# A change to a kernel

A Trainium2 kernel in raw Bass. Each change is traced through the code before it is run; then its result is given, and at the end why.

## The inputs

From the reference program:

~~~python
D_MODEL = 1024
BATCH = 1
SEQ = 256
DEPTH = 2
N_MIXERS = 2
N_A_LAYERS = (DEPTH + N_MIXERS - 1) // N_MIXERS
N_B_LAYERS = DEPTH // N_MIXERS
ATTN_HEAD_DIM = 128
ATTN_HEADS = D_MODEL // ATTN_HEAD_DIM
MOBA_BLOCK = 256
MOBA_TOPK = 3
Q_CHUNK = 128
ROPE_THETA = 10000.0
SSM_EXPAND = 2
SSM_D_INNER = SSM_EXPAND * D_MODEL
SSM_HEAD_DIM = 64
SSM_HEADS = SSM_D_INNER // SSM_HEAD_DIM
SSM_GROUPS = 8
SSM_HEADS_PER_GROUP = SSM_HEADS // SSM_GROUPS
SSM_STATE = 128
SSM_CONV = 4
SSM_CHUNK = 128
SSM_CONV_DIM = SSM_D_INNER + 2 * SSM_GROUPS * SSM_STATE
SSM_IN_DIM = SSM_D_INNER + SSM_CONV_DIM + SSM_HEADS
D_FF = 2816
EPS = 1e-6
DEPTH_2 = 1
HG_HEADS = 8
HG_DK = 128
HG_DV = D_MODEL // HG_HEADS
HG_CHUNK = 64
RET_HEADS = 8
RET_DV = D_MODEL // RET_HEADS
RET_DK = RET_DV // 2
RET_CHUNK = 128
ROPE_BASE = 10000.0
HG_Q = HG_HEADS * HG_DK
HG_V = HG_HEADS * HG_DV
RET_Q = RET_HEADS * RET_DK
RET_V = RET_HEADS * RET_DV
D_IN = sum(SPLITS)
_drawn_inputs = setup_inputs
def setup_inputs(seed=0):
    out = dict(first_inputs(seed))
    for name, value in second_inputs(seed + 1).items():
        if name != "x":
            out[name + "_2"] = value
    return out
def setup_inputs(seed=0):
    import zlib
    import numpy as np
    out = dict(_drawn_inputs(seed))
    spreads = {}
    factors = {'attn_q_norm': 4.641,
     'attn_k_norm': 5.414,
     'ssm_conv_b': 3.041,
     'norm_g_2': 6.492,
     'b_ada_2': 6.115,
     'hg_lb_logits_2': 8.0,
     'hg_norm_g_2': 8.0,
     'ret_norm_g_2': 8.0}
    for name, (base, spread) in spreads.items():
        noise = np.random.default_rng([zlib.crc32(name.encode()), seed]).standard_normal(out[name].shape)
        drawn = base * np.exp(spread * noise) if base else spread * noise
        out[name] = __import__('jax').numpy.asarray(drawn.astype(out[name].dtype))
    for name, factor in factors.items():
        out[name] = (out[name] * factor).astype(out[name].dtype)
    return out
~~~

## The kernel

This version passes the check below. Parts that the changes do not touch are left out, as marked.

~~~python
from contextlib import ExitStack
import numpy as np
import concourse.bass as bass
from concourse import mybir
F32 = mybir.dt.float32
R32 = mybir.dt.float32r
I32 = mybir.dt.int32
U32 = mybir.dt.uint32
ALU = mybir.AluOpType
ACT = mybir.ActivationFunctionType
X_AXIS = mybir.AxisListType.X
P = 128
SEQ = 256
TT = SEQ // P
D = 1024
KD = D // P
FF = 2816
FC = 256
NFC = FF // FC
EPS = 1e-6
HEADS = 8
HD = 128
SCALE = HD ** -0.5
# ... lines 24 to 27 left out
SH = 32
HPG = SH // GROUPS
# ... lines 30 to 35 left out
HG_C = 64
LEVELS = 6
RH = 8
RDK = 64
# ... lines 40 to 81 left out
    keep = np.broadcast_to((np.arange(SEQ) % HG_C != 0) * 1.0, (P, SEQ))
# ... lines 83 to 98 left out
FFNS = ("ffn1_0", "ffn2_0", "ffn1_1", "ffn2_1")
FIRST_UNIT, UNITS = {}, 0
# ... lines 101 to 105 left out
def build(nc, w, out):
    with ExitStack() as ctx:
        sems = {}
        def sem(name):
            if name not in sems:
                sems[name] = ctx.enter_context(nc.semaphore(name))
            return sems[name]
        counts = {}
        def in_order(engine, name):
            def order(*instructions):
                for i in instructions:
                    i.then_inc(sem(name), 1)
                counts[name] = counts.get(name, 0) + len(instructions)
                engine.wait_ge(sem(name), counts[name])
            return order
        top = [-(-nc.sbuf_base // 64) * 64]
        def at(offset, name, shape, dt=F32):
# ... lines 123 to 126 left out
        def keep(name, shape, dt=F32):
            t, top[0] = at(top[0], name, shape, dt)
            return t
# ... lines 130 to 137 left out
        hT_hi, hT_lo = hT[:, :, 0, :], hT[:, :, 1, :]
# ... lines 139 to 149 left out
        sumsq = keep("sumsq", [P, 2, TT])
        meansq = keep("meansq", [P, TT])
        rstd = keep("rstd", [P, TT])
        half_rstd_and_use = keep("half_rstd_and_use", [P, TT + 1])
        half_rstd, table_use = half_rstd_and_use[:, 0:TT], half_rstd_and_use[:, TT:TT + 1]
        neg_half = keep("neg_half", [P, 2 * SH])
        gate2 = keep("gate2", [P, D])
# ... lines 157 to 162 stand in the diff
            a, n = FIRST[name]
            return const1[:, a:a + n]
        ident, ones = c1("ident"), c1("ones")
# ... lines 166 to 177 left out
        xn = norm("xn", [P, TT, D])
        ffn, _ = region(WORK + 7 * 8192)
        hidT = ffn("hidT", [P, 2, SEQ])
        hidT_parts = ((hidT_hi, hidT_lo), (ffn("odd_hidT_hi", [P, 2, SEQ], R32), ffn("odd_hidT_lo", [P, 2, SEQ], R32)))
# ... lines 182 to 188 left out
        late, _ = region(late_start)
# ... lines 190 to 221 left out
        xT = r("xT", [P, 2, 4, SEQ])
# ... lines 223 to 239 left out
        for zone in ("exp", "pair", "query", "key", "sum", "value", "ret_qk", "ret_v", "out_gate"):
            second[zone] = r_end[0]
            r_end[0] += 8192
        second["att"] = ffn_tiles
        def zoned(zone, name, shape, dt=F32, offset=0):
# ... lines 245 to 250 stand in the diff
        hg_q = zoned("query", "hg_q", [P, HEADS, SEQ])
        hg_k = zoned("key", "hg_k", [P, HEADS, SEQ])
        hg_b = zoned("sum", "hg_b", [P, HEADS, SEQ])
        hg_v = zoned("value", "hg_v", [P, TT, D])
        hg_joint = zoned("att", "hg_joint", [P, HEADS * TT, 2 * HG_C])
# ... lines 256 to 280 left out
        lb_top = r("lb_top", [P, HEADS])
        lb_e = r("lb_e", [P, 2, HEADS])
        hg_last = r("hg_last", [P, HEADS, SEQ // HG_C])
# ... lines 284 to 290 stand in the diff
        def halves_of(name, k0, n0, width=512):
            src = w[name][0].rearrange("(k p) n -> p k n", p=P)
# ... lines 293 to 301 left out
        def split_hi(act, unit, step=0, per=0):
# ... lines 303 to 306 left out
            if unit >= SLOTS:
                act.wait_ge(sem("unit_used"), n - (SLOTS - 1))
# ... lines 309 to 311 left out
            act.activation(to, src, ACT.Copy).then_inc(sem("hi_ready"), 1)
        def split_lo(dve, unit, step=0, per=0):
            if unit >= UNITS:
                return
            n, slot, _ = place(unit, step, per)
            dve.wait_ge(sem("hi_ready"), n + 1)
            to, src, hi = w_lo[:, slot, :], raw[:, slot, :], w_hi[:, slot, :]
            if unit == FIRST_UNIT["ssm_dt"]:
                to = step_weights(w_hi, slot)[:, :, SH:2 * SH]
                src, hi = (step_weights(part, slot)[:, :, 0:SH] for part in (raw, w_hi))
            dve.tensor_tensor(to, src, hi.bitcast(F32), ALU.subtract).then_inc(sem("lo_ready"), 1)
# ... lines 323 to 340 left out
        def linear_unit(pe, unit, k0, tiles, a_hi, a_lo, banks, ready=None):
# ... lines 342 to 357 left out
            m.then_inc(sem("unit_used"), 1)
# ... lines 359 to 368 left out
                m.then_inc(sem("unit_used" if t else first_done), 1)
        def turned_chunk(pe, unit, banks, ready=None, between=None):
            for j in range(2):
                hi, lo = use_unit(pe, unit + j)
# ... lines 373 to 389 left out
                m.then_inc(sem("unit_used"), 1)
# ... lines 391 to 395 left out
        def joint_chunk(pe, unit, banks, ready=None):
            for j in range(2):
                hi, lo = use_unit(pe, unit + j)
# ... lines 399 to 405 left out
                for kk in range(4):
                    k = 4 * j + kk
                    for c, b in enumerate(banks):
                        m = pe.matmul(psum[:, b, 0:SEQ], lo[:, kk, c * P:(c + 1) * P], hT_hi[:, k, :], start=False,
# ... lines 410 to 426 stand in the diff
                act.activation(xn[:, t, cs], x[:, t, cs], ACT.Square, scale=D ** -0.5, accum_out=sumsq[:, h, t:t + 1])\
                   .then_inc(sem("sumsq"), 1)
# ... lines 429 to 438 stand in the diff
                squares(act, n)
# ... lines 440 to 451 stand in the diff
        def rstd_count(n, t=0):
# ... lines 453 to 465 stand in the diff
            order(pool.tensor_scalar(meansq[:, :], sumsq[:, 0, :], 1.0, EPS, ALU.mult, ALU.add))
            pool.wait_ge(sem("sumsq"), 4 * (n + 1))
            order(pool.tensor_tensor(meansq[:, :], meansq[:, :], sumsq[:, 1, :], ALU.add))
            pool.tensor_tensor(rstd[:, :], meansq[:, :], neg_half[:, 0:TT], ALU.pow).then_inc(sem("rstd"), 1)
        def ffn_norm_pool(pool, n):
# ... lines 471 to 482 stand in the diff
                for unit in early:
                    split_lo(dve, unit)
                if not all_first:
                    hT_lo_tiles(dve, n, gain, range(4, KD))
            for unit in late:
# ... lines 488 to 500 stand in the diff
                return
            for k in range(KD):
                for t in range(TT):
                    if k % 4 == 0:
                        if n:
                            pe.wait_ge(sem("x_added"), 4 * (n - 1) + 2 * (k // 4) + t + 1)
                        else:
                            pe.wait_ge(sem("x_in"), 16 * TT)
                    m = pe.transpose(turned_x(n, k)[:, t * P:(t + 1) * P],
# ... lines 510 to 515 stand in the diff
            return u0, u0 + 2, u0 + 4, u0 + 3 * TAIL - 2
        def ffn_sp(sp, f, names, layer):
            first, second_, loop, last = ffn_units(f)
# ... lines 519 to 552 left out
        def ffn_pe(pe, f, n, before_last=None):
            done = NFC * FFNS.index(f)
            first, second_, loop, last = ffn_units(f)
            def gate_and_up(u, c, parity, step=0, per=0, ready=False):
                banks = pair_banks(parity)
                for j in range(2):
                    n_, slot, _ = place(u + j, step, per)
                    hi, lo = (part[:, slot, :].rearrange("p (k n) -> p k n", k=4) for part in (w_hi, w_lo))
# ... lines 561 to 567 left out
                            pe.wait_ge(sem("hT_hi"), KD * n + k + 1)
# ... lines 569 to 584 left out
                    m.then_inc(sem("unit_used"), 1)
            def banks_free(c):
                pe.wait_ge(sem("ffn_hid"), done + c - 1)
            def down(u, c, parity, step=0, per=0, start=False):
                n_, slot, _ = place(u, step, per)
                pe.wait_ge(sem("lo_ready"), n_ + 1)
                pe.wait_ge(sem("ffn_hidT"), done + c + 1)
                hi, lo = (part[:, slot, :].rearrange("p (k n) -> p k n", k=2) for part in (w_hi, w_lo))
                for k in range(2):
                    for t in range(TT):
                        a, b = (part[:, k, t * P:(t + 1) * P] for part in hidT_parts[parity])
                        for h in range(2):
                            to, cs = psum[:, 4 + 2 * t + h, :], slice(512 * h, 512 * h + 512)
                            pe.matmul(to, a, hi[:, k, cs], start=start and k == 0, stop=False)
                            pe.matmul(to, a, lo[:, k, cs], start=False, stop=False)
                            m = pe.matmul(to, b, hi[:, k, cs], start=False, stop=False)
                m.then_inc(sem("unit_used"), 1)
            def last_down(u, c):
# ... lines 603 to 618 stand in the diff
            gate_and_up(loop, 2, 0)
# ... lines 620 to 630 left out
            gate_and_up(last, TAIL, TAIL % 2)
            down(last + 2, TAIL - 2, TAIL % 2)
            down(last + 3, TAIL - 1, (TAIL - 1) % 2)
            if before_last:
# ... lines 635 to 641 stand in the diff
                act.wait_ge(sem("unit_used"), place(u + 1, step, per)[0] + 1)
                act.wait_ge(sem("ffn_hid"), done + c)
                for t in range(TT):
                    act.activation(silu_g[:, t, :], psum[:, pair_banks(parity)[t], 0:FC], ACT.Silu,
                                   scale=rstd[:, t:t + 1]).then_inc(sem("ffn_silu"), 1)
            def hidden_hi(c, parity):
                act.wait_ge(sem("ffn_turned"), len(BLOCKS) * (done + c + 1))
                act.activation(hidT_parts[parity][0][:, :, :], hidT[:, :, :], ACT.Copy).then_inc(sem("ffn_hidT_hi"), 1)
            split_hi(act, first + SLOTS)
            act.wait_ge(sem("rstd"), rstd_count(n))
            silu(first, 0, 0)
            split_hi(act, first + 1 + SLOTS)
            split_hi(act, second_ + SLOTS)
            hidden_hi(0, 0)
            silu(second_, 1, 1)
            split_hi(act, second_ + 1 + SLOTS)
            def chunk(u, c, parity, step=0, per=0):
                split_hi(act, u + SLOTS, step, per)
                hidden_hi(c - 1, 1 - parity)
                silu(u, c, parity, step, per)
                split_hi(act, u + 1 + SLOTS, step, per)
                split_hi(act, u + 2 + SLOTS, step, per)
            with act.Fori(0, TAIL // 2 - 1) as s:
                for i in range(2):
                    chunk(loop + 3 * i, 2 * s + 2 + i, i, s, 6)
            split_hi(act, last + SLOTS)
# ... lines 668 to 673 stand in the diff
            split_hi(act, last + 3 + SLOTS)
        def ffn_dve(dve, f, before_last=None, ada=None):
            done = NFC * FFNS.index(f)
            first, second_, loop, last = ffn_units(f)
            def times_gate(c, parity):
                dve.wait_ge(sem("ffn_silu"), TT * (done + c + 1))
                dve.wait_ge(sem("ffn_turned"), len(BLOCKS) * (done + c))
# ... lines 681 to 683 left out
            def turn(c):
                dve.wait_ge(sem("ffn_hid"), done + c + 1)
                dve.wait_ge(sem("ffn_hidT"), done + c)
# ... lines 687 to 691 left out
            def hidden_lo(c, parity):
                dve.wait_ge(sem("ffn_hidT_hi"), done + c + 1)
                hi, lo = hidT_parts[parity]
# ... lines 695 to 726 left out
            split_lo(dve, last + 1 + SLOTS)
            hidden_lo(TAIL, TAIL % 2)
            split_lo(dve, last + 2 + SLOTS)
# ... lines 730 to 744 stand in the diff
        def load_rows(engine, names, landed):
# ... lines 746 to 752 left out
        def start_pool(pool):
            pool.memset(neg_half[:, :], -0.5).then_inc(sem("neg_half"), 1)
            pool.wait_ge(sem("neg_half"), 1)
# ... lines 756 to 783 left out
        ADA_PIECES = 3
        ADA_ORDER = [(k, piece) for k in range(KD) for piece in range(ADA_PIECES)]
# ... lines 786 to 793 left out
                    pool.wait_ge(sem("ada"), ADA_PIECES * (k - 1))
# ... lines 795 to 800 left out
                dve.wait_ge(sem("ada"), ADA_PIECES * (k - 1) + piece + 1)
# ... lines 802 to 804 left out
                                     ALU.mult, ALU.add).then_inc(sem("ada"), 1)
# ... lines 806 to 853 left out
        def start_dve(dve):
# ... lines 855 to 859 left out
            def first_lo(k):
# ... lines 861 to 865 left out
                part = dve.tensor_tensor(w_lo[:, 0, cs], raw[:, 0, cs], w_hi[:, 0, cs].bitcast(F32), ALU.subtract)
                if k == 3:
                    part.then_inc(sem("lo_ready"), 1)
# ... lines 869 to 878 left out
        def rope_tables_dve(dve):
            dve.wait_ge(sem("trig"), 1)
            sin, cos = trig[:, 0, :, :], trig[:, 1, :, :]
            for g, name in enumerate(("q", "k")):
                for part, half, table, sign, h in (("cos", 0, cos, 1.0, 0), ("cos", 1, cos, 1.0, 1),
                                                   ("sin", 0, sin, -1.0, 1), ("sin", 1, sin, 1.0, 0)):
                    gain = gains[:, g:g + 1, h * HALF:(h + 1) * HALF].broadcast_to([P, TT, HALF])
                    dve.scalar_tensor_tensor(rope_c[name, part][:, :, half, :], table, sign, gain, ALU.mult, ALU.mult)\
# ... lines 887 to 912 stand in the diff
            return ap.rearrange("p t (h d) -> p t h d", d=HD)
        QKV_COLUMNS = (0, D, 512, D + 512, 2 * D, 2 * D + 512)
# ... lines 915 to 933 left out
        def attn_pe(pe):
# ... lines 935 to 945 left out
            def wo_tile(j, k, ts=range(TT), high=True, low=True):
                n = BY_ROWS[j][1]
                pe.wait_ge(sem("lo_ready" if low else "hi_ready"), u + j + 1)
                hi, lo = (part[:, (u + j) % SLOTS, :].rearrange("p (k n) -> p k n", k=4) for part in (w_hi, w_lo))
# ... lines 950 to 960 left out
                    m.then_inc(sem("unit_used" if t else "out_part"), 1)
# ... lines 962 to 1014 left out
            act.wait_ge(sem("rstd"), rstd_count(1))
# ... lines 1016 to 1020 left out
                    act.wait_ge(sem("unit_used"), u + i + 1)
# ... lines 1022 to 1066 left out
                act.wait_ge(sem("bias"), h + 1)
# ... lines 1068 to 1117 left out
            dve.wait_ge(sem("unit_used"), u + 3)
# ... lines 1119 to 1121 left out
                    dve.wait_ge(sem("unit_used"), u + 4)
# ... lines 1123 to 1161 left out
                   .then_inc(sem("bias"), 1)
# ... lines 1163 to 1182 left out
                dve.wait_ge(sem("unit_used"), u + units * (h + 1))
# ... lines 1184 to 1186 left out
        def add_half(dve, h, banks, ts=range(TT)):
            cs = slice(512 * h, 512 * h + 512)
            for t in ts:
                dve.tensor_tensor(x[:, t, cs], psum[:, banks[t], :], x[:, t, cs], ALU.add).then_inc(sem("x_added"), 1)
# ... lines 1191 to 1205 left out
        def ssm_sp(sp):
# ... lines 1207 to 1213 left out
            for i, (h, q) in enumerate(OUT_UNITS):
                u = FIRST_UNIT["ssm_out"] + i
                load_unit(sp, u, [(raw_unit(u % SLOTS)[:, k:k + 2, :], src)
# ... lines 1217 to 1224 stand in the diff
                slot = FIRST_UNIT["ssm_dt"] % SLOTS
                for k in range(KD):
                    m = pe.matmul(psum[:, 6, :], w_hi[:, slot, 2 * SH * k:2 * SH * k + P], hT[:, k, :, :], start=k == 0,
                                  stop=k == KD - 1)
                m.then_inc(sem("unit_used"), 1)
            def turn_steps():
                pe.wait_ge(sem("head_rows"), 1)
                pe.wait_ge(sem("step_parts"), 1)
                for t in range(TT):
                    for part in range(2):
                        at_ = part * SEQ + t * P
                        m = pe.matmul(psum[:, 7, (3 + t) * SH:(4 + t) * SH], step_rows[:, at_:at_ + P], fold[:, :],
                                      start=part == 0, stop=part == 1)
                m.then_inc(sem("dt_turned"), 1)
            for c in range(CHUNKS):
                if c == DT_CHUNK:
# ... lines 1241 to 1246 stand in the diff
                if 1 <= c <= X_CHUNKS:
                    ssm_turn(pe, c - 1)
# ... lines 1249 to 1258 left out
            def z_unit(j):
# ... lines 1260 to 1264 left out
                hi, lo = use_unit(pe, FIRST_UNIT["ssm_z"] + j)
# ... lines 1266 to 1272 left out
                m.then_inc(sem("unit_used"), 1)
# ... lines 1274 to 1345 left out
                act.wait_ge(sem("unit_used"), FIRST_UNIT["ssm_z"] + 2 * q + 2)
# ... lines 1347 to 1359 left out
                    act.wait_ge(sem("unit_used"), FIRST_UNIT["ssm_dt"] + 1)
# ... lines 1361 to 1375 left out
                act.wait_ge(sem("unit_used"), u + 2)
# ... lines 1377 to 1522 left out
            group_rstd(2)
            group_rstd(3)
# ... lines 1525 to 1533 stand in the diff
            def differences(i):
                g, t = divmod(i, TT)
# ... lines 1536 to 1538 left out
                for hh in range(HPG):
                    h = HPG * g + hh
                    dve.scalar_tensor_tensor(cum(i)[:, hh, :], cum(i)[:, hh, :],
                                             per_token["a_sum"][:, t, h:h + 1], c1("causal_t"),
                                             ALU.subtract, ALU.add).then_inc(sem("ssm_diff"), 1)
# ... lines 1544 to 1657 left out
            dve.wait_ge(sem("unit_used"), u + 6)
# ... lines 1659 to 1662 left out
                    dve.wait_ge(sem("unit_used"), u + 8)
# ... lines 1664 to 1670 left out
        NT = len(TURNED)
# ... lines 1672 to 1678 left out
        def second_sp(sp):
# ... lines 1680 to 1687 left out
            sp.dma_start(out[0, 0:P, :], xn[:, 0, :]).then_inc(sem("stored"), 16)
            sp.wait_ge(sem("final_1"), 1)
            sp.dma_start(out[0, P:SEQ, D // 2:D], xn[:, 1, D // 2:D]).then_inc(sem("stored"), 16)
# ... lines 1691 to 1697 stand in the diff
                for k in range(4 * half, 4 * half + 4):
# ... lines 1699 to 1706 left out
            for i in range(TICKS):
# ... lines 1708 to 1710 left out
                hi, lo = use_unit(pe, u + 2 * NT + i)
# ... lines 1712 to 1721 left out
                m.then_inc(sem("unit_used"), 1)
# ... lines 1723 to 1734 left out
        def first_rows_of_out2(pe, unit, n, turn_m):
            hi, lo = use_unit(pe, unit)
# ... lines 1737 to 1752 left out
            m.then_inc(sem("unit_used"), 1)
# ... lines 1754 to 1764 left out
                    m.then_inc(sem("unit_used" if t and cs.stop == 512 else "down_part"), 1)
# ... lines 1766 to 1772 left out
        def second_pe_tick(pe, i):
# ... lines 1774 to 1826 left out
            if i == RET_SCORES:
                pe.wait_ge(sem("ret_T"), 4)
                for n in range(RH * TT):
                    j, odd, t = n // 4, n // 2 % 2, n % 2
                    rows, ts = slice(odd * RDK, (odd + 1) * RDK), slice(t * P, (t + 1) * P)
                    at_ = j % 2 * SEQ + t * P
# ... lines 1833 to 1867 left out
        def second_act(act):
# ... lines 1869 to 1890 stand in the diff
                n0, b = CHUNKS2[c], pair_banks(c)[0]
                src = psum[:, b:b + 2, :]
                cs = slice(n0 % D, n0 % D + 512)
                if n0 < HG_Z:
                    act.activation(hg_v[:, :, cs], src, ACT.Copy).then_inc(sem("in2_out"), 1)
                elif n0 < RQ:
                    act.activation(gate_a[:, :, cs], src, ACT.Silu).then_inc(sem("in2_out"), 1)
                elif n0 < RV:
                    act.activation(ret_qk[:, :, (n0 - RQ) // 512, :], src, ACT.Copy).then_inc(sem("in2_out"), 1)
                elif n0 < RZ:
                    act.activation(ret_v[:, :, cs], src, ACT.Copy).then_inc(sem("in2_out"), 1)
# ... lines 1902 to 1909 left out
            for c in range(NT):
                split_hi(act, u + 2 * c + SLOTS)
                act.wait_ge(sem("unit_used"), u + 2 * c + 2)
                act.activation(joint_out(c), joint_half(c, 1), ACT.Copy).then_inc(sem("in2_low"), 1)
# ... lines 1914 to 1939 left out
                act.wait_ge(sem("rstd"), rstd_count(7, t))
# ... lines 1941 to 2056 left out
            last_norm_pool(pool)
        def last_norm_pool(pool):
# ... lines 2059 to 2065 stand in the diff
            pool.wait_ge(sem("last_squares"), LAST_PIECES)
            pool.tensor_tensor(rstd[:, 1:2], last_ms[:, LAST_PIECES:LAST_PIECES + 1], neg_half[:, 0:1], ALU.pow)\
                .then_inc(sem("rstd"), 1)
        def across_tokens(row):
            return row.unsqueeze(1).broadcast_to([P, TT, row.shape[1]])
        def head_rstd_pool(pool, a):
            pool.wait_ge(sem("head_ss"), TT * (a + 1))
            order = in_order(pool, "gpsimd_order")
            order(pool.tensor_scalar(head_ms[:, a, :], head_ss[:, a, :], 1.0 / HD, EPS, ALU.mult, ALU.add))
            pool.tensor_tensor(head_rstd[:, a, :], head_ms[:, a, :], neg_half[:, 0:TT * HEADS], ALU.pow)\
                .then_inc(sem("head_rstd"), 1)
# ... lines 2077 to 2102 stand in the diff
            order(dve.tensor_scalar(lb_rest[:, :], lb[:, :], -1.0, 1.0, ALU.mult, ALU.add))
            u = FIRST_UNIT["in2"]
            for c in range(NT):
                split_lo(dve, u + 2 * c + SLOTS)
# ... lines 2107 to 2124 left out
                    dve.tensor_tensor_scan(hg_b[:, h, :], c2("keep"), hg_b[:, h, :], 0.0, ALU.mult, ALU.add)\
# ... lines 2126 to 2142 left out
            for n, (t, a, width) in enumerate(LAST):
                cs = slice(a, a + width)
                if t:
                    if n == len(LAST) - 1:
                        dve.wait_ge(sem("unit_used"), FIRST_UNIT["out2"] + 4)
                    elif a == 0:
                        dve.wait_ge(sem("unit_used"), FIRST_UNIT["out2"] + 3)
                    else:
                        dve.wait_ge(sem("down_part"), 3 * len(FFNS) + n)
                else:
                    dve.wait_ge(sem("down_part"), 3 * len(FFNS) + 1 + a // 512)
                bank = LAST_BANKS[n - 3] if n >= 3 else pair_banks(a // 512)[t]
                order(dve.tensor_tensor(scaled[:, t, cs], psum[:, bank, 0:width], gate2[:, cs], ALU.mult))
                dve.tensor_tensor(x[:, t, cs], scaled[:, t, cs], x[:, t, cs], ALU.add).then_inc(sem("x_added"), 1)
                if n == 1:
                    dve.wait_ge(sem("gain_in"), 32)
                    dve.wait_ge(sem("x_added"), 4 * 6 + 2)
                    for i in range(TT):
# ... lines 2161 to 2167 stand in the diff
                    if n > 3:
                        dve.wait_ge(sem("last_squares"), n - 3)
                    dve.tensor_tensor_reduce(scaled[:, t, cs], x[:, t, cs], x[:, t, cs], 1.0 / D, last_ms[:, n - 3:n - 2],
                                             ALU.mult, ALU.add, last_ms[:, n - 2:n - 1]).then_inc(sem("last_squares"), 1)
            cs = HALVES[1]
            for t in range(TT):
                dve.wait_ge(sem("rstd"), rstd_count(7, t))
# ... lines 2175 to 2181 stand in the diff
            n = 2 * (CHUNKS2[c] >= GB) + CHUNKS2[c] % D // 512
            to = (gate_b if n >= 2 else gate_a)[:, :, 512 * (n % 2):512 * (n % 2 + 1)]
# ... lines 2184 to 2187 left out
        def lo_of_m(dve, half):
            for k in range(4 * half, 4 * half + 4):
                dve.wait_ge(sem("mT_hi"), (k | 1) + 1)
                dve.tensor_tensor(mT_lo[:, k, :], psum[:, 4 + k // 2, (k % 2) * SEQ:(k % 2 + 1) * SEQ],
                                  mT_hi[:, k, :].bitcast(F32), ALU.subtract).then_inc(sem("mT"), 1)
# ... lines 2193 to 2298 left out
        def _(act):
            start_act(act)
            ffn_act(act, "ffn1_0", 0)
            attn_act(act)
            norm_act(act, 2, ("ffn2_norm", 0), True, FIRST_UNIT["ffn2_0"] - 1 + SLOTS)
# ... lines 2304 to 2310 stand in the diff
            ffn_act(act, "ffn2_1", 5)
            second_act(act)
        @block.vector
        def _(dve):
            start_dve(dve)
            ffn_dve(dve, "ffn1_0", before_last=other_vectors_dve)
            attn_dve(dve)
# ... lines 2318 to 2324 stand in the diff
            second_dve(dve)
        @block.tensor
# ... lines 2327 to 2357 left out
~~~

## The check

Each version is built for the chip and then run in the instruction-level simulator with its race detector on. The run must end, and the outputs must be finite and agree with the reference within bounds. A version can fail by a data race, a semaphore race, a deadlock, NaN or inf, wrong values, a read of memory that it has not written, or a refusal by the build. The simulator fills memory that was never written with NaN and refuses most reads of bytes that still belong to an earlier tile.

## Change 1, to the kernel above

~~~diff
--- before.py
+++ after.py
@@ -157,6 +157,8 @@
         mod_cols = keep("mod_cols", [P, 16])
         gain2 = keep("gain2", [P, KD])
         silu_c = keep("silu_c", [P, KD])
+        last_ms = keep("last_ms", [P, 4])
+        ones_r = keep("ones_r", [P, P], R32)
         WORK = -(-top[0] // 128) * 128
         psum = ctx.enter_context(nc.psum_tensor("psum", [P, 8, 512], F32))
         def c1(name):
@@ -245,6 +247,8 @@
             return at(second[zone] + offset, name, shape, dt)[0]
         ada_in = zoned("pair", "ada_in", [P, 2, 3 * D])
         ada = zoned("sum", "ada", [P, 3 * D], offset=12 * D)
+        ada_hi = zoned("pair", "ada_hi", [P, D], R32)
+        ada_lo = zoned("pair", "ada_lo", [P, D], R32, offset=4 * D)
         h_tmp = zoned("pair", "h_tmp", [P, KD, SEQ])
         hg_exp = zoned("exp", "hg_exp", [P, HEADS, SEQ])
         hg_pair = zoned("pair", "hg_pair", [P, HEADS, SEQ])
@@ -284,7 +288,6 @@
         head_ss = r("head_ss", [P, 2, TT * HEADS])
         head_ms = r("head_ms", [P, 2, TT * HEADS])
         head_rstd = r("head_rstd", [P, 2, TT * HEADS])
-        last_ms = r("last_ms", [P, 4])
         def c2(name):
             a, n = SECOND[name]
             return const2[:, a:a + n]
@@ -410,17 +413,19 @@
                                       stop=k == KD - 1, skip_group_check=True)
                 m.then_inc(sem("unit_used"), 1)
         def turned_x_bank(n, k):
-            banks = {0: (2, 3, 4, 6, 7), 2: (4, 5, 6, 7, 2), 4: (2, 7, 4, 6, 5), 5: (2, 3, 4, 5, 6), 6: (2, 5, 4, 6, 7)}.get(n, (2, 3, 4, 6, 5))
+            banks = {0: (2, 3, 4, 6, 7), 2: (4, 5, 6, 7, 2), 4: (4, 5, 6, 7), 5: (2, 3, 4, 5, 6), 6: (2, 5, 4, 6, 7)}.get(n, (2, 3, 4, 6, 5))
+            if len(banks) == 4:
+                return banks[k // 2]
             return banks[k if k < 2 else k // 2 + 1]
         def turned_x(n, k):
-            at_ = (k % 2) * SEQ if k >= 2 else 0
+            at_ = (k % 2) * SEQ if k >= 2 or n == 4 else 0
             return psum[:, turned_x_bank(n, k), at_:at_ + SEQ]
-        def last_of_bank(k):
-            return k if k < 2 else k | 1
+        def last_of_bank(n, k):
+            return k if k < 2 and n != 4 else k | 1
         def squares(act, n, parts=((0, 0), (0, 1), (1, 0), (1, 1))):
             for h, t in parts:
                 if n:
-                    act.wait_ge(sem("x_added"), 4 * (n - 1) + 2 * h + t + 1)
+                    act.wait_ge(sem("x_added"), 4 * (n - 1) + (2 * t + h if n in BY_TILE else 2 * h + t) + 1)
                 else:
                     act.wait_ge(sem("x_in"), 16 * TT)
                 cs = slice(512 * h, 512 * (h + 1))
@@ -429,10 +434,10 @@
         HALVES = (slice(0, D // 2), slice(D // 2, D))
         def norm_act(act, n, gain, deferred, late_unit=UNITS):
             if not deferred:
-                squares(act, n)
-                act.wait_ge(sem("rstd"), rstd_count(n, 0))
-                for cs in HALVES:
-                    act.activation(xn[:, 0, cs], x[:, 0, cs], ACT.Copy, scale=rstd[:, 0:1]).then_inc(sem("xn_0"), 1)
+                squares(act, n, [(0, 0), (1, 0), (0, 1)])
+                for t, cs in ((0, HALVES[0]), (0, HALVES[1]), (1, HALVES[1])):
+                    act.wait_ge(sem("rstd"), rstd_count(n, t))
+                    act.activation(xn[:, t, cs], x[:, t, cs], ACT.Copy, scale=rstd[:, t:t + 1]).then_inc(sem("xn_act"), 1)
             if gain:
                 hT_hi_tiles(act, n, gain, range(KD))
             if deferred:
@@ -440,12 +445,12 @@
             split_hi(act, late_unit)
         def hT_hi_tiles(act, n, gain, ks):
             for k in ks:
-                act.wait_ge(sem("xT"), KD * n + last_of_bank(k) + 1)
+                act.wait_ge(sem("xT"), KD * n + last_of_bank(n, k) + 1)
                 act.activation(hT_hi[:, k, :], turned_x(n, k), ACT.Copy, scale=col(gain[0], gain[1] + k))\
                    .then_inc(sem("hT_hi"), 1)
         def hT_lo_tiles(dve, n, gain, ks):
             for k in ks:
-                dve.wait_ge(sem("hT_hi"), KD * n + last_of_bank(k) + 1)
+                dve.wait_ge(sem("hT_hi"), KD * n + last_of_bank(n, k) + 1)
                 dve.scalar_tensor_tensor(hT_lo[:, k, :], turned_x(n, k), col(gain[0], gain[1] + k),
                                          hT_hi[:, k, :].bitcast(F32), ALU.mult, ALU.subtract).then_inc(sem("hT"), 1)
         BY_TILE = (4, 6)
@@ -453,13 +458,16 @@
             return n + sum(m < n for m in BY_TILE) + t + 1
         def tokenwise_norm_pool(pool, n):
             order = in_order(pool, "gpsimd_order")
-            pool.wait_ge(sem("sumsq"), 4 * n + 2)
-            order(pool.tensor_scalar(meansq[:, :], sumsq[:, 0, :], 1.0, EPS, ALU.mult, ALU.add))
-            for t in range(TT):
-                ts = slice(t, t + 1)
-                pool.wait_ge(sem("sumsq"), 4 * n + 2 + t + 1)
-                order(pool.tensor_tensor(meansq[:, ts], meansq[:, ts], sumsq[:, 1, ts], ALU.add))
-                pool.tensor_tensor(rstd[:, ts], meansq[:, ts], neg_half[:, ts], ALU.pow).then_inc(sem("rstd"), 1)
+            done = 4 * n
+            pool.wait_ge(sem("sumsq"), done + 1)
+            order(pool.tensor_scalar(meansq[:, 0:1], sumsq[:, 0, 0:1], 1.0, EPS, ALU.mult, ALU.add))
+            pool.wait_ge(sem("sumsq"), done + 2)
+            order(pool.tensor_tensor(meansq[:, 0:1], meansq[:, 0:1], sumsq[:, 1, 0:1], ALU.add))
+            pool.tensor_tensor(rstd[:, 0:1], meansq[:, 0:1], neg_half[:, 0:1], ALU.pow).then_inc(sem("rstd"), 1)
+            pool.wait_ge(sem("sumsq"), done + 3)
+            pool.tensor_scalar(meansq[:, 1:2], sumsq[:, 0, 1:2], 1.0, EPS, ALU.mult, ALU.add).then_inc(sem("last_low"), 1)
+            pool.wait_ge(sem("sumsq"), done + 4)
+            pool.tensor_tensor(rstd[:, 1:2], last_ms[:, 0:1], neg_half[:, 0:1], ALU.pow).then_inc(sem("rstd"), 1)
         def norm_pool(pool, n):
             order = in_order(pool, "gpsimd_order")
             pool.wait_ge(sem("sumsq"), 4 * n + 2)
@@ -471,12 +479,18 @@
             norm_pool(pool, n)
             pool.wait_ge(sem("rstd"), rstd_count(n))
             pool.tensor_scalar(half_rstd[:, :], rstd[:, :], 0.5, 0.0, ALU.mult, ALU.add).then_inc(sem("half_rstd"), 1)
+        def last_squares_dve(dve, n):
+            dve.wait_ge(sem("x_added"), 4 * n)
+            dve.wait_ge(sem("last_low"), BY_TILE.index(n) + 1)
+            last = x[:, 1, HALVES[1]]
+            dve.tensor_tensor_reduce(xn[:, 1, HALVES[1]], last, last, 1.0 / D, meansq[:, 1:2], ALU.mult, ALU.add,
+                                     last_ms[:, 0:1]).then_inc(sem("sumsq"), 1)
         def norm_dve(dve, n, gain, deferred, units=()):
             early, late = units[:-1], units[-1:]
             if not deferred:
                 dve.wait_ge(sem("rstd"), rstd_count(n, 1))
-                for cs in HALVES:
-                    dve.tensor_scalar(xn[:, 1, cs], x[:, 1, cs], rstd[:, 1:2], None, ALU.mult).then_inc(sem("xn_1"), 1)
+                cs = HALVES[0]
+                dve.tensor_scalar(xn[:, 1, cs], x[:, 1, cs], rstd[:, 1:2], None, ALU.mult).then_inc(sem("xn_dve"), 1)
             if gain:
                 all_first = n in (2, 3, 5)
                 hT_lo_tiles(dve, n, gain, range(KD if all_first else 4))
@@ -488,13 +502,16 @@
                 split_lo(dve, unit)
         def second_and_third(stage):
             return FIRST_UNIT[stage] + 1, FIRST_UNIT[stage] + 2
-        def norm_pe(pe, n, deferred, xn_before=0):
+        def norm_pe(pe, n, deferred, ts=range(TT)):
             if not deferred:
                 pe.wait_ge(sem("x_added"), 4 * n)
-                for t in range(TT):
+                i = BY_TILE.index(n)
+                for t in ts:
                     for k in range(KD):
-                        if k % 4 == 0:
-                            pe.wait_ge(sem(f"xn_{t}"), xn_before + k // 4 + 1)
+                        if k == 0 and t:
+                            pe.wait_ge(sem("xn_dve"), i + 1)
+                        elif k % 4 == 0:
+                            pe.wait_ge(sem("xn_act"), 3 * i + (3 if t else k // 4 + 1))
                         m = pe.transpose(turned_x(n, k)[:, t * P:(t + 1) * P], xn[:, t, k * P:(k + 1) * P], ident)
                         if t:
                             m.then_inc(sem("xT"), 1)
@@ -510,6 +527,11 @@
                                      x[:, t, k * P:(k + 1) * P], ident)
                 m.then_inc(sem("xT"), 1)
         TAIL = NFC - 1
+        TOKENWISE = ("ffn1_1", "ffn2_1")
+        def last_parts(f):
+            if f in TOKENWISE:
+                return [(t, h) for t in range(TT) for h in range(2)]
+            return [(t, h) for h in range(2) for t in range(TT)]
         BLOCKS = [(a, b) for b in range(P // 32) for a in range(P // 32)]
         def ffn_units(f):
             u0 = FIRST_UNIT[f]
@@ -603,16 +625,14 @@
                 hi, lo = (part[:, u % SLOTS, :].rearrange("p (k n) -> p k n", k=2) for part in (w_hi, w_lo))
                 pe.wait_ge(sem("lo_ready"), u + 1)
                 pe.wait_ge(sem("ffn_hidT"), done + c + 1)
-                for h in range(2):
-                    cs = slice(512 * h, 512 * h + 512)
-                    for t in range(TT):
-                        for k in range(2):
-                            to = psum[:, 4 + 2 * t + h, :]
-                            a, b = (part[:, k, t * P:(t + 1) * P] for part in hidT_parts[c % 2])
-                            pe.matmul(to, a, hi[:, k, cs], start=False, stop=False)
-                            pe.matmul(to, a, lo[:, k, cs], start=False, stop=False)
-                            m = pe.matmul(to, b, hi[:, k, cs], start=False, stop=k == 1)
-                        m.then_inc(sem("unit_used" if h and t else "down_part"), 1)
+                for part, (t, h) in enumerate(last_parts(f)):
+                    to, cs = psum[:, 4 + 2 * t + h, :], slice(512 * h, 512 * h + 512)
+                    for k in range(2):
+                        a, b = (both[:, k, t * P:(t + 1) * P] for both in hidT_parts[c % 2])
+                        pe.matmul(to, a, hi[:, k, cs], start=False, stop=False)
+                        pe.matmul(to, a, lo[:, k, cs], start=False, stop=False)
+                        m = pe.matmul(to, b, hi[:, k, cs], start=False, stop=k == 1)
+                    m.then_inc(sem("unit_used" if part == 3 else "down_part"), 1)
             gate_and_up(first, 0, 0, ready=True)
             gate_and_up(second_, 1, 1)
             banks_free(2)
@@ -635,7 +655,7 @@
                 pe.wait_ge(sem("ffn_hid"), done + NFC)
                 before_last(pe)
             last_down(last + 4, TAIL)
-        def ffn_act(act, f, n):
+        def ffn_act(act, f, n, before_last=None):
             done = NFC * FFNS.index(f)
             first, second_, loop, last = ffn_units(f)
             def silu(u, c, parity, step=0, per=0):
@@ -668,6 +688,8 @@
             hidden_hi(TAIL - 1, (TAIL - 1) % 2)
             silu(last, TAIL, TAIL % 2)
             split_hi(act, last + 1 + SLOTS)
+            if before_last:
+                before_last(act)
             act.wait_ge(sem("unit_used"), last + 3)
             hidden_hi(TAIL, TAIL % 2)
             split_hi(act, last + 2 + SLOTS)
@@ -730,15 +752,14 @@
             if before_last:
                 before_last(dve)
             dve.wait_ge(sem("half_rstd"), FFNS.index(f) + 1)
-            for h in range(2):
+            for part, (t, h) in enumerate(last_parts(f)):
                 cs = slice(512 * h, 512 * h + 512)
-                for t in range(TT):
-                    if h and t:
-                        dve.wait_ge(sem("unit_used"), last + 5)
-                    else:
-                        dve.wait_ge(sem("down_part"), 3 * FFNS.index(f) + 2 * h + t + 1)
-                    dve.scalar_tensor_tensor(x[:, t, cs], psum[:, 4 + 2 * t + h, :], half_rstd[:, t:t + 1], x[:, t, cs],
-                                             ALU.mult, ALU.add).then_inc(sem("x_added"), 1)
+                if part == 3:
+                    dve.wait_ge(sem("unit_used"), last + 5)
+                else:
+                    dve.wait_ge(sem("down_part"), 3 * FFNS.index(f) + part + 1)
+                dve.scalar_tensor_tensor(x[:, t, cs], psum[:, 4 + 2 * t + h, :], half_rstd[:, t:t + 1], x[:, t, cs],
+                                         ALU.mult, ALU.add).then_inc(sem("x_added"), 1)
         def start_sp(sp):
             for t in range(TT):
                 sp.dma_start(x[:, t, :], w["x"][0, t * P:(t + 1) * P, :]).then_inc(sem("x_in"), 16)
@@ -887,26 +908,36 @@
                        .then_inc(sem("rope_tables"), 1)
         def gate2_pe(pe):
             pe.wait_ge(sem("ada"), ADA_PIECES * KD)
+            pe.wait_ge(sem("ada_parts"), 3)
             for h in range(2):
-                m = pe.matmul(psum[:, h, :], ones, ada[:, 2 * D + 512 * h:2 * D + 512 * (h + 1)],
-                              start=True, stop=True)
+                cs = slice(512 * h, 512 * (h + 1))
+                pe.matmul(psum[:, 2 + h, :], ones_r[:, :], ada_hi[:, cs], start=True, stop=False)
+                m = pe.matmul(psum[:, 2 + h, :], ones_r[:, :], ada_lo[:, cs], start=False, stop=True)
             m.then_inc(sem("mod_ready"), 1)
+        def gate2_parts_act(act):
+            act.activation(ones_r[:, :], ones, ACT.Copy).then_inc(sem("ada_parts"), 1)
+            act.wait_ge(sem("ada"), ADA_PIECES * KD)
+            act.activation(ada_hi[:, :], ada[:, 2 * D:3 * D], ACT.Copy).then_inc(sem("ada_parts"), 1)
+        def gate2_parts_dve(dve):
+            dve.wait_ge(sem("ada_parts"), 2)
+            dve.tensor_tensor(ada_lo[:, :], ada[:, 2 * D:3 * D], ada_hi[:, :].bitcast(F32), ALU.subtract)\
+               .then_inc(sem("ada_parts"), 1)
         def gate2_dve(dve):
             dve.wait_ge(sem("mod_ready"), 1)
-            dve.tensor_copy(gate2[:, :].rearrange("p (a n) -> p a n", a=2), psum[:, 0:2, :])\
+            dve.tensor_copy(gate2[:, :].rearrange("p (a n) -> p a n", a=2), psum[:, 2:4, :])\
                .then_inc(sem("mod_read"), 1)
         MOD_TILE = P // 4
         def mod_pe(pe):
             for j in range(2 * KD):
                 for g in range(0, P, MOD_TILE):
-                    m = pe.matmul(psum[g:g + MOD_TILE, 3, j * MOD_TILE:(j + 1) * MOD_TILE],
+                    m = pe.matmul(psum[g:g + MOD_TILE, 0, j * MOD_TILE:(j + 1) * MOD_TILE],
                                   ada[:, j * P + g:j * P + g + MOD_TILE], ones[:, 0:MOD_TILE], start=True, stop=True)
             m.then_inc(sem("mod_ready"), 1)
         def mod_dve(dve):
             dve.wait_ge(sem("mod_ready"), 2)
-            dve.tensor_copy(mod_cols[:, :], psum[:, 3, :].rearrange("p (j n) -> p j n", n=MOD_TILE)[:, :, 0])\
+            dve.tensor_copy(mod_cols[:, :], psum[:, 0, :].rearrange("p (j n) -> p j n", n=MOD_TILE)[:, :, 0])\
                .then_inc(sem("mod_read"), 1)
-            dve.wait_ge(sem("mod_read"), 2)
+            dve.wait_ge(sem("mod_read"), 1)
             dve.scalar_tensor_tensor(gain2[:, :], mod_cols[:, KD:2 * KD], 1.0, col("norm_g_2", 0, KD),
                                      ALU.add, ALU.mult).then_inc(sem("gain2"), 1)
         def heads(ap):
@@ -1217,8 +1248,9 @@
                                   for k, src in halves_of("ssm_w_out", 4 * q, 512 * h)])
         def ssm_pe(pe):
             gate2_pe(pe)
+            norm_pe(pe, 4, False, (0,))
             mod_pe(pe)
-            norm_pe(pe, 4, False)
+            norm_pe(pe, 4, False, (1,))
             pe.wait_ge(sem("mod_read"), 1)
             def step_sizes():
                 use_unit(pe, FIRST_UNIT["ssm_dt"])
@@ -1241,6 +1273,8 @@
                     step_sizes()
                 if c >= 2:
                     pe.wait_ge(sem("conv_out"), 4 * (c - 1))
+                elif c:
+                    pe.wait_ge(sem("mod_read"), 2)
                 b = 2 * (c % 2)
                 turned_chunk(pe, xbc_unit(c), (b, b + 1), ("hT", KD * 4) if c == 0 else None,
                              turn_steps if c == DT_CHUNK else None)
@@ -1525,9 +1559,15 @@
         def by_channel(ap):
             return ap.unsqueeze(2).broadcast_to([P, HPG, SP])
         def ssm_dve(dve):
+            last_squares_dve(dve, 4)
+            norm_dve(dve, 4, None, False)
+            mod_dve(dve)
+            early, late = second_and_third("ssm_xbc")
+            hT_lo_tiles(dve, 4, ("mix_norm", KD), range(4))
+            split_lo(dve, early)
+            hT_lo_tiles(dve, 4, ("mix_norm", KD), range(4, KD))
+            split_lo(dve, late)
             gate2_dve(dve)
-            mod_dve(dve)
-            norm_dve(dve, 4, ("mix_norm", KD), False, second_and_third("ssm_xbc"))
             order = in_order(dve, "vector_order")
             raw_, a, b, s, p, e = (per_token[n][:, :, :] for n in ("dt_raw", "dt_a", "dt_b", "dt_s", "dt_p", "dt_exp"))
             across = lambda ap: ap.unsqueeze(1).broadcast_to([P, TT, SH])
@@ -1691,7 +1731,7 @@
             sp.wait_ge(sem("stored"), 16 * (TT + 1))
         def second_pe(pe):
             keep_busy(pe, BUSY_BEFORE_XN)
-            norm_pe(pe, 6, False, TT)
+            norm_pe(pe, 6, False)
             u = FIRST_UNIT["in2"]
             def turn_m(half):
                 pe.wait_ge(sem("m"), half + 1)
@@ -1869,22 +1909,26 @@
             norm_act(act, 6, None, False)
             act.wait_ge(sem("gain2"), 1)
             def modulated(k):
-                act.wait_ge(sem("xT"), 6 * KD + last_of_bank(k) + 1)
+                act.wait_ge(sem("xT"), 6 * KD + last_of_bank(6, k) + 1)
                 act.activation(h_tmp[:, k, :], turned_x(6, k), ACT.Identity, bias=mod_cols[:, k:k + 1],
                                scale=gain2[:, k:k + 1]).then_inc(sem("h_act"), 1)
             def hi_of_h(k):
-                act.wait_ge(sem("h_act" if k & 2 else "h_dve"), 2 * (k // 4) + k % 2 + 1)
+                act.wait_ge(sem("h_act"), 2 * (k // 4) + k % 2 + 1)
                 act.activation(hT_hi[:, k, :], h_tmp[:, k, :], ACT.Copy).then_inc(sem("hT_hi"), 1)
+            def hi_at_once(k):
+                act.wait_ge(sem("xT"), 6 * KD + last_of_bank(6, k) + 1)
+                act.activation(hT_hi[:, k, :], turned_x(6, k), ACT.Identity, bias=mod_cols[:, k:k + 1],
+                               scale=gain2[:, k:k + 1]).then_inc(sem("hT_hi"), 1)
             for k in (0, 4):
-                hi_of_h(k)
+                hi_at_once(k)
+                hi_at_once(k + 1)
                 modulated(k + 2)
-                hi_of_h(k + 1)
                 modulated(k + 3)
                 hi_of_h(k + 2)
                 hi_of_h(k + 3)
             split_hi(act, FIRST_UNIT["in2"] - 1 + SLOTS)
-            act.wait_ge(sem("lb_diff"), 2)
-            act.activation(lb_e[:, :, :], lb_e[:, :, :], ACT.Exp).then_inc(sem("lb_e"), 1)
+            act.wait_ge(sem("lb_parts"), 2)
+            act.activation(lb_e[:, :, :], lb_e[:, :, :], ACT.Exp).then_inc(sem("lb_parts"), 1)
             u = FIRST_UNIT["in2"]
             def leave(c):
                 act.wait_ge(sem("unit_used"), u + 2 * c + 2)
@@ -2059,7 +2103,7 @@
             order = in_order(pool, "gpsimd_order")
             pool.wait_ge(sem("sumsq"), 4 * 7 + 2)
             pool.tensor_scalar(meansq[:, :], sumsq[:, 0, :], 1.0, EPS, ALU.mult, ALU.add).then_inc(sem("last_low"), 1)
-            pool.wait_ge(sem("last_low"), 1)
+            pool.wait_ge(sem("last_low"), len(BY_TILE) + 1)
             pool.wait_ge(sem("sumsq"), 4 * 7 + 3)
             order(pool.tensor_tensor(meansq[:, 0:1], meansq[:, 0:1], sumsq[:, 1, 0:1], ALU.add))
             pool.tensor_tensor(rstd[:, 0:1], meansq[:, 0:1], neg_half[:, 0:1], ALU.pow).then_inc(sem("rstd"), 1)
@@ -2077,26 +2121,24 @@
         def second_dve(dve):
             l0, l1 = col("hg_lb_logits_2", 0, HEADS), col("hg_lb_logits_2", HEADS, HEADS)
             order = in_order(dve, "vector_order")
+            early, late = second_and_third("in2")
+            last_squares_dve(dve, 6)
             order(dve.tensor_tensor(lb_top[:, :], l0, l1, ALU.max))
             for n, l in enumerate((l0, l1)):
-                dve.tensor_tensor(lb_e[:, n, :], l, lb_top[:, :], ALU.subtract).then_inc(sem("lb_diff"), 1)
-            early, late = second_and_third("in2")
+                dve.tensor_tensor(lb_e[:, n, :], l, lb_top[:, :], ALU.subtract).then_inc(sem("lb_parts"), 1)
             norm_dve(dve, 6, None, False)
             def modulated(k):
-                dve.wait_ge(sem("xT"), 6 * KD + last_of_bank(k) + 1)
+                dve.wait_ge(sem("hT_hi"), 6 * KD + last_of_bank(6, k) + 1)
                 dve.tensor_scalar(h_tmp[:, k, :], turned_x(6, k), gain2[:, k:k + 1], mod_cols[:, k:k + 1],
                                   ALU.mult, ALU.add).then_inc(sem("h_dve"), 1)
-            modulated(0)
-            modulated(1)
             for k in range(KD):
-                if k == 2:
-                    modulated(4)
-                    modulated(5)
+                if k % 4 < 2:
+                    modulated(k)
                 if k == 4:
                     split_lo(dve, early)
                 second_dve_lo(dve, k)
             split_lo(dve, late)
-            dve.wait_ge(sem("lb_e"), 1)
+            dve.wait_ge(sem("lb_parts"), 3)
             order(dve.tensor_tensor(lb_top[:, :], lb_e[:, 0, :], lb_e[:, 1, :], ALU.add))
             order(dve.reciprocal(lb_rest[:, :], lb_top[:, :]))
             order(dve.tensor_tensor(lb[:, :], lb_e[:, 0, :], lb_rest[:, :], ALU.mult))
@@ -2161,7 +2203,7 @@
                         dve.tensor_tensor(scaled[:, i, cs], x[:, i, cs], gain_row[:, cs], ALU.mult)\
                            .then_inc(sem("gained_x"), 1)
                 if n == 2:
-                    dve.wait_ge(sem("last_low"), 1)
+                    dve.wait_ge(sem("last_low"), len(BY_TILE) + 1)
                     order(dve.tensor_copy(last_ms[:, 0:1], meansq[:, 1:2]))
                 if n >= 3:
                     dve.wait_ge(sem("x_added"), 4 * 6 + n + 1)
@@ -2175,7 +2217,10 @@
                 dve.scalar_tensor_tensor(xn[:, t, cs], x[:, t, cs], rstd[:, t:t + 1], gain_row[:, cs],
                                          ALU.mult, ALU.mult).then_inc(sem("final_1" if t else "final_0"), 1)
         def second_dve_lo(dve, k):
-            dve.wait_ge(sem("hT_hi"), 6 * KD + k + 1)
+            if k % 4 >= 2:
+                dve.wait_ge(sem("hT_hi"), 6 * KD + k + 1)
+            else:
+                dve.wait_ge(sem("h_dve"), 2 * (k // 4) + k % 2 + 1)
             dve.tensor_tensor(hT_lo[:, k, :], h_tmp[:, k, :], hT_hi[:, k, :].bitcast(F32), ALU.subtract)\
                .then_inc(sem("hT"), 1)
         def gate(dve, c):
@@ -2304,7 +2349,7 @@
             silu_c_act(act)
             ffn_act(act, "ffn2_0", 2)
             norm_act(act, 3, ("ffn1_norm", KD), True, FIRST_UNIT["ffn1_1"] - 1 + SLOTS)
-            ffn_act(act, "ffn1_1", 3)
+            ffn_act(act, "ffn1_1", 3, gate2_parts_act)
             ssm_act(act)
             norm_act(act, 5, ("ffn2_norm", KD), True, FIRST_UNIT["ffn2_1"] - 1 + SLOTS)
             second_loads(act)
@@ -2318,7 +2363,7 @@
             norm_dve(dve, 2, ("ffn2_norm", 0), True, second_and_third("ffn2_0"))
             ffn_dve(dve, "ffn2_0", ada=ADA_ORDER[0:len(ADA_ORDER) // 2])
             norm_dve(dve, 3, ("ffn1_norm", KD), True, second_and_third("ffn1_1"))
-            ffn_dve(dve, "ffn1_1", ada=ADA_ORDER[len(ADA_ORDER) // 2:])
+            ffn_dve(dve, "ffn1_1", before_last=gate2_parts_dve, ada=ADA_ORDER[len(ADA_ORDER) // 2:])
             ssm_dve(dve)
             norm_dve(dve, 5, ("ffn2_norm", KD), True, second_and_third("ffn2_1")[1:])
             ffn_dve(dve, "ffn2_1")
~~~

### Trace

1. Hunks in order.
- `last_ms` moves from `r` to `keep`; new `ones_r` [P,128] R32.
- New `ada_hi`, `ada_lo` (4 KiB each) in zone "pair".
- Norm 4 transposes use banks 4 to 7, two k per bank; `last_of_bank` takes n.
- `squares`, `norm_act`, `tokenwise_norm_pool`, `last_squares_dve`, `norm_dve` and `norm_pe` split norms 4 and 6 by token; semaphores `xn_act`, `xn_dve`, `last_low`.
- `last_parts` reorders the last down pieces of ffn1_1 and ffn2_1.
- gate2 uses a hi/lo product in banks 2,3 (`ada_parts`); mod uses bank 0; `mod_read` values swap.
- ssm PE and DVE are reordered.
- `second_act` and `second_dve` share h differently; `lb_parts` replaces two names.

2. Does x_added still name the right piece? For ffn1_1, DVE adds in order (t,h) = (0,0),(0,1),(1,0),(1,1). `squares` at n=4 waits 12+2t+h+1, so h0t0 waits 13, h1t0 waits 14, h0t1 waits 15. The PE increments `down_part` on parts 0 to 2 and `unit_used` on part 3. DVE waits `3*2+part+1` = 7, 8, 9, then `last + 5`. The deferred norms that wait by 2h+t are 1, 2, 3 and 5, and norms 1 and 3 follow ffn1_0 and ffn2_0, which keep the old order. The numbering agrees.

3. Can `sumsq` be met by a wrong increment? At n=4, done=16. ACT supplies 17, 18, 19 in program order, for h0t0, h1t0 and h0t1. Pool reads `sumsq[:,0,0]` after 17, `sumsq[:,1,0]` after 18, `sumsq[:,0,1]` after 19, then raises `last_low` to 1. DVE's reduction waits `last_low` 1 first, so its increment can only be the 20th. Pool's wait at 20 then covers `last_ms`. At n=6 the values are 25 to 28 and `last_low` 2. At the end both waiters use 3. No mix-up is possible.

4. Is the sum right? `meansq[:,1:2]` holds the first half plus EPS and seeds the reduction, whose scale is 1/D, with the same operand layout as the existing reduction on `last_ms`. That completes the mean square. Rstd counts: norm 4 gives 5 and 6, norm 5 gives 7, norm 6 gives 8 and 9, matching `rstd_count`.

5. xn overwrites. DVE's scratch output is `xn[:,1,HALVES[1]]`; ACT overwrites it only after rstd 6, which follows DVE's sumsq increment. DVE overwrites ACT's square scratch in `xn[:,1,HALVES[0]]` after the same count. PE waits `xn_act` 3i+1, 3i+2 for token 0, `xn_dve` i+1 at t=1 k=0, and 3i+3 at k=4. For i=1 these are 4, 5, 2, 6. Each half has its own wait.

6. Norm 4 PSUM. Banks 4 to 7 held the down sums; `norm_pe` waits x_added 16, after DVE's reads. xT rises only for t=1, and ACT for k=0 waits 32+2, so both tiles of bank 4 are written. DVE waits hT_hi 34 before reading bank 4. The Trainium skill's PSUM page makes any two engines on one bank and quadrant an error, reads included; here PE, ACT and DVE each hand over a finished bank.

7. gate2 and mod banks. Tail chunk 10 uses pair 0 and chunk 9 the other pair, and `last_down` waits `ffn_hidT` for chunk 10, so banks 0 to 3 have been read. mod fills bank 0 (16 groups of 32 columns). Chunk 0 writes banks 0,1 after `mod_read` 1, which `mod_dve` now gives first. Chunk 1 writes 2,3 after `mod_read` 2 from `gate2_dve`. DVE reaches `gate2_dve` after splitting the second and third units; the same splits preceded chunk work before, and chunk 0 does not wait for gate2. No cycle appears.

8. Could `gate2_parts_act` deadlock? It waits ada 24 before `hidden_hi(TAIL)`. DVE's first printed need for that result is `hidden_lo(TAIL)`. Between it and the added `before_last` only `split_lo(dve, last + 2 + SLOTS)` stands, so the ada pieces lie earlier, in left-out lines. `split_lo(dve, last + 1 + SLOTS)` needs the split that ACT issues just before its new block. DVE can therefore reach 24. `gate2_parts_dve` waits for 2, PE for 3; each is reached in turn.

9. New bytes. `ada_hi`/`ada_lo` cover the first 8 KiB of the 24 KiB `ada_in`. ACT writes after all 24 ada increments, so DVE has read `ada_in`; DVE writes `ada_lo` after `ada_parts` 2. `ada` lies 12 KiB past the start of "sum", in other zones. xn cannot lie in "pair", since `h_tmp` fills that zone while later k of xn are still transposed. Whether an ssm preload enters "pair" before `gate2_pe` is in left-out lines.

10. Operand rules. `ones_r` and both halves are R32, produced by an ACT copy and a DVE subtract exactly as `w_hi`/`w_lo` are. Moving width is 512 columns, one bank. `ones` is a slice of const1, as `ident` is; its load stands in left-out lines. Ones are exact, so hi plus lo restores the sum closely.

11. Second stage. ACT makes hT_hi 0,1 directly, h_tmp 2,3, then hT_hi 2,3; likewise 4 to 7. `hi_of_h` waits h_act 1,2,3,4 for k=2,3,6,7. DVE's `modulated` handles 0,1,4,5, waiting hT_hi 49, 50, 54, 54: for bank 6 both ACT reads are over. Banks 2 and 5 hold one k each. `second_dve_lo` waits h_dve 1,2,3,4 or hT_hi. hi and lo may round the affine differently, but lo subtracts the actual hi, so the pair stays consistent. `lb_parts` runs 2 then 3.

12. Space. `keep` grows by 528 bytes plus alignment; the total cannot be formed from the printed lines.

13. Weighing. No printed line yields a failure. The riskiest new access is ACT writing `ada_hi` over `ada_in`, closed by `act.wait_ge(sem("ada"), ADA_PIECES * KD)`; residual doubt lies in unseen users of the "pair" zone and in the SBUF total. The forecast is a pass.

Verdict before the run: it passes the check (chance of passing: 77 in 100).

### Result

The version passed the check. It also gave the right result on a Trainium2 chip.

## Why change 1 passed

A near version failed with a data race:

~~~text
PsumBankConflict: PSUM bank conflict (core 0): Activation READ(psum) and the earlier DVE READ(psum) both use PSUM bank 2, partitions 0-31, and nothing orders them: the earlier instruction is DVE instruction #1429 and engine Activation is only synchronized with DVE instructions through #1428.
[cut]
~~~

From that version to this one:

~~~diff
--- before.py
+++ after.py
@@ -2129,5 +2129,5 @@
             norm_dve(dve, 6, None, False)
             def modulated(k):
-                dve.wait_ge(sem("xT"), 6 * KD + last_of_bank(6, k) + 1)
+                dve.wait_ge(sem("hT_hi"), 6 * KD + last_of_bank(6, k) + 1)
                 dve.tensor_scalar(h_tmp[:, k, :], turned_x(6, k), gain2[:, k:k + 1], mod_cols[:, k:k + 1],
                                   ALU.mult, ALU.add).then_inc(sem("h_dve"), 1)
@@ -2218,6 +2218,7 @@
                                          ALU.mult, ALU.mult).then_inc(sem("final_1" if t else "final_0"), 1)
         def second_dve_lo(dve, k):
-            dve.wait_ge(sem("hT_hi"), 6 * KD + k + 1)
-            if k % 4 < 2:
+            if k % 4 >= 2:
+                dve.wait_ge(sem("hT_hi"), 6 * KD + k + 1)
+            else:
                 dve.wait_ge(sem("h_dve"), 2 * (k // 4) + k % 2 + 1)
             dve.tensor_tensor(hT_lo[:, k, :], h_tmp[:, k, :], hT_hi[:, k, :].bitcast(F32), ALU.subtract)\
~~~

The easiest place to break was the second stage's shared PSUM reads. Before the change, DVE alone read the banks of k = 0, 1, 4, 5, because `hi_of_h` took its input from `h_tmp` after `h_dve`. Now ACT's `hi_at_once(k)` reads `turned_x(6, k)` too, so banks 2, 5 and 6 each have two readers. The Trainium skill's PSUM page counts two engines reading one bank and quadrant as a collision, reads included; the message applies the same rule.

In the near version DVE's `modulated` waited only on `xT`, the very count that `hi_at_once` waits for, so both could read at once. The message names ACT and DVE reads of bank 2 with nothing ordering them. Bank 2 holds k = 0, so the pair is likely `hi_at_once(0)` and `modulated(0)`.

The passing line is `dve.wait_ge(sem("hT_hi"), 6 * KD + last_of_bank(6, k) + 1)`: 49, 50, 54, 54 for k = 0, 1, 4, 5. Each count is reached only after ACT's last read of that bank; 54 covers k = 4 and 5 in bank 6. DVE does not read norm 6's transposes in banks 4 and 7, as `modulated` in ACT handles k = 2, 3, 6, 7. With that wait in place, `second_dve_lo` needs only `h_dve` for k = 0, 1, 4, 5.

The trace in hindsight. The forecast was right. Step 11 decided it: it gave `modulated` the waits 49, 50, 54, 54 and found ACT's reads of bank 6 over by then, which is what the near version lacked. The weighing put the greatest risk elsewhere, on `ada_hi` over `ada_in`.



Step 8 placed the ada pieces before `before_last` through left-out lines, step 9 left other users of the "pair" zone open, and step 12 could not form the space total. The build and the simulator run answer these for this version, and the chip run gave the right result.

To carry over. When a second engine begins to read a PSUM bank straight from its source, check that one reader waits for the other's last read of that bank, not just for the producer, since two reads also collide.
